# A change to a kernel

A Trainium2 kernel in raw Bass for eight cores. Each change is traced through the code before it is run; then its result is given, and at the end why.

## The inputs

From the reference program:

~~~python
D_MODEL = 1024
BATCH = 16
SEQ = 2048
DEPTH = 2
GRID_W = 64
CTX_LEN = 256
N_EVEN = (DEPTH + 1) // 2
N_ODD = DEPTH // 2
A_WIDTH = D_MODEL // 2
DIFF_HEADS = 4
DIFF_DH = 64
DIFF_VDIM = 2 * DIFF_DH
DIFF_QK = DIFF_HEADS * 2 * DIFF_DH
B_WIDTH = DIFF_HEADS * DIFF_VDIM
EVEN_IN = 3 * A_WIDTH + 2 * DIFF_QK + B_WIDTH
EVEN_MIX = A_WIDTH + B_WIDTH
C_WIDTH = D_MODEL // 2
C_GROUPS = 4
C_GROUP_DIM = C_WIDTH // C_GROUPS
NA_HEADS = 8
NA_DH = 64
D_WIDTH = NA_HEADS * NA_DH
ODD_IN = C_WIDTH + 3 * D_WIDTH
ODD_MIX = C_WIDTH + D_WIDTH
NA_KR_MAX = 8
NA_KC = 16
D_FF = 2816
N_EXPERTS = 8
TOP_K = 2
D_FF_EXPERT = 3584
ROPE_THETA = 10000.0
LN_EPS = 1e-5
RMS_EPS = 1e-5
Q_BLOCK = 128
NEG_INF = -1e30
DEEPNORM_ALPHA = (2 * DEPTH) ** 0.25
DEEPNORM_BETA = (8 * DEPTH) ** -0.25
kernel_name = 'hybrid_diffusion_conv_diffattn_fnet_natten_moe'
def setup_inputs(seed: int = 0) -> dict:
    key = jax.random.key(seed)
    ks = jax.random.split(key, 32)
    d = D_MODEL
    beta = DEEPNORM_BETA
    def nrm(k, shape, scale):
        return jax.random.normal(k, shape, jnp.float32) * scale
    return {
        'x': nrm(ks[0], (BATCH, SEQ, d), 1.0),
        'c': nrm(ks[1], (BATCH, d), 1.0),
        'ctx': nrm(ks[2], (BATCH, CTX_LEN, d), 1.0),
        'c_ctx': nrm(ks[3], (d,), 1.0),
        'w_mod': nrm(ks[4], (DEPTH, d, 6 * d), d ** -0.5),
        'b_mod': nrm(ks[5], (DEPTH, 6 * d), 0.02),
        'ln_g': 1.0 + nrm(ks[6], (DEPTH, 2, d), 0.02),
        'ln_b': nrm(ks[7], (DEPTH, 2, d), 0.02),
        'e_w_in': nrm(ks[8], (N_EVEN, d, EVEN_IN), d ** -0.5),
        'e_conv': nrm(ks[9], (N_EVEN, 3, A_WIDTH), 3 ** -0.5),
        'e_lam_q1': nrm(ks[10], (N_EVEN, DIFF_DH), 0.1),
        'e_lam_k1': nrm(ks[11], (N_EVEN, DIFF_DH), 0.1),
        'e_lam_q2': nrm(ks[12], (N_EVEN, DIFF_DH), 0.1),
        'e_lam_k2': nrm(ks[13], (N_EVEN, DIFF_DH), 0.1),
        'e_subln_g': 1.0 + nrm(ks[14], (N_EVEN, DIFF_VDIM), 0.02),
        'e_w_o': nrm(ks[15], (N_EVEN, EVEN_MIX, d), beta * EVEN_MIX ** -0.5),
        'e_ffn_gate': nrm(ks[16], (N_EVEN, d, D_FF), d ** -0.5),
        'e_ffn_up': nrm(ks[17], (N_EVEN, d, D_FF), d ** -0.5),
        'e_ffn_down': nrm(ks[18], (N_EVEN, D_FF, d), beta * D_FF ** -0.5),
        'o_w_in': nrm(ks[19], (N_ODD, d, ODD_IN), d ** -0.5),
        'o_rpb': nrm(ks[20], (N_ODD, NA_HEADS, 2 * NA_KR_MAX - 1, 2 * NA_KC - 1), 0.1),
        'o_w_o': nrm(ks[21], (N_ODD, ODD_MIX, d), beta * ODD_MIX ** -0.5),
        'o_router': nrm(ks[22], (N_ODD, d, N_EXPERTS), d ** -0.5),
        'o_exp_gate': nrm(ks[23], (N_ODD, N_EXPERTS, d, D_FF_EXPERT), d ** -0.5),
        'o_exp_up': nrm(ks[24], (N_ODD, N_EXPERTS, d, D_FF_EXPERT), d ** -0.5),
        'o_exp_down': nrm(ks[25], (N_ODD, N_EXPERTS, D_FF_EXPERT, d), beta * D_FF_EXPERT ** -0.5),
    }
~~~

## The kernel

This version passes the check below. Parts that the changes do not touch are left out, as marked.

~~~python
import contextlib
import itertools
import math
import numpy as np
import ml_dtypes
import concourse.bass as bass
import concourse.mybir as mybir
from concourse.ap import AP
from concourse.bass_utils import run_bass_kernel_spmd
F32 = mybir.dt.float32
BF16 = mybir.dt.bfloat16
I32 = mybir.dt.int32
# ... lines 13 to 17 left out
D = 1024
L = 2048
LC = 256
TT = L + LC
NT = TT // 128
DEPTH = 2
ALPHA = (2 * DEPTH) ** 0.25
LN_EPS = 1e-5
# ... lines 26 to 28 left out
N_EXP = 8
D_FFE = 3584
GRID_W = 64
CHE = D_FFE // 128
NGRP = CHE // 4
TM = 512
MAXROW = 4096 + TM
class Sched:
# ... lines 37 to 39 left out
        self.ops = []
        self._stack = []
    def op(self, eng, fn, reads=(), writes=(), tile=None, alts=None):
        self.ops.append(dict(eng=eng, fn=fn, reads=tuple(reads), writes=tuple(writes),
                             dma=False, semkey=None, barrier=False, tile=tile, alts=alts))
    def dma(self, queue, fn, reads=(), writes=(), semkey=None, free=False, tile=None, pace=None):
        assert semkey is not None
        self.ops.append(dict(eng=queue, fn=fn, reads=tuple(reads), writes=tuple(writes),
                             dma=True, semkey=semkey, barrier=False, free=free, tile=tile, alts=(fn, fn), pace=pace))
    def capture(self):
        self._stack.append(self.ops)
        self.ops = []
    def end_capture(self):
        c = self.ops
        self.ops = self._stack.pop()
        return c
    def extend_interleaved(self, lists):
        n = max(len(l) for l in lists)
        for i in range(n):
            for l in lists:
                if i < len(l):
                    self.ops.append(l[i])
    def barrier(self, fn):
        self.ops.append(dict(eng="dve", fn=fn, reads=(), writes=(), dma=False, semkey=None,
                             barrier=True))
    def run(self):
        nc = self.nc
        ops = self.ops
# ... lines 68 to 147 left out
                key = ("dma", o["semkey"])
# ... lines 149 to 154 left out
        before = {}
# ... lines 156 to 166 left out
        waited = {e: {} for e in self.ENGS}
# ... lines 168 to 176 left out
                if key[0] == "dma" and issued.get(key, 0) > val and not (o["dma"] and ("dma", o["semkey"]) == key):
                    print("SCHED WARNING: partial DMA-sem wait", key, val, issued[key], "op", i, o["eng"])
            if o["dma"]:
                issued[("dma", o["semkey"])] = sig[i][1]
# ... lines 181 to 187 left out
        with contextlib.ExitStack() as st:
# ... lines 189 to 194 left out
            def make(engname):
                def emit(eng, items, mode):
                    for (i, wl) in items:
                        for key, val in wl:
                            eng.wait_ge(sems[key], val)
                        o = ops[i]
                        fn = o["fn"] if mode == 3 else (o["alts"][mode - 1] if mode else None)
                        s = sig[i]
                        if fn is None and s is None:
                            continue
                        inst = fn(eng) if fn is not None else eng.nop()
                        if s is not None:
                            assert inst is not None, "op %d returned no instruction" % i
                            inst.then_inc(sems[s[0]], s[2])
                def bulk(eng, items, tile):
                    pre = dict(before[tile])
                    for _, wl in items:
                        for key, val in wl:
                            if key[0] == "dma" and sigop[(key, val)] < first[tile]:
                                pre[key] = max(val, pre.get(key, 0))
                    for key, val in pre.items():
                        eng.wait_ge(sems[key], val)
                    ns = sum(1 for i, _ in items if sig[i] is not None)
                    if ns:
                        self.tick(engname, eng).then_inc(sems[("eng", engname)], ns)
                    post = {}
                    for _, wl in items:
                        for key, val in wl:
                            post[key] = max(val, post.get(key, 0))
                    for key, val in post.items():
                        if val > pre.get(key, 0) and key != ("eng", engname):
                            eng.wait_ge(sems[key], val)
                def body(eng):
                    for n_, (tile, grp) in enumerate(itertools.groupby(streams[engname], key=lambda x: ops[x[0]].get("tile"))):
                        items = list(grp)
                        if tile is None:
                            emit(eng, items, 3)
                            continue
                        with eng.register("md_%s_%d" % (engname, n_)) as r:
                            eng.reg_load(r, self.mode_ap(tile))
                            with eng.If_eq(r, 3):
                                emit(eng, items, 3)
                            with eng.Else():
                                with eng.If_eq(r, 2):
                                    emit(eng, items, 2)
                                with eng.Else():
                                    with eng.If_eq(r, 1):
                                        emit(eng, items, 1)
                                    with eng.Else():
                                        if engname == "sp":
                                            emit(eng, items, 0)
                                        else:
                                            bulk(eng, items, tile)
                return body
            block.tensor(make("pe"))
            block.scalar(make("act"))
            block.vector(make("dve"))
            block.gpsimd(make("pool"))
            block.sync(make("sp"))
def host_consts():
# ... lines 255 to 258 left out
    row = (t // GRID_W).astype(np.float32)
# ... lines 260 to 297 left out
def flat_ap(t, offset, dims):
    return AP(t, offset, [list(d) for d in dims])
class K:
    def __init__(self, NB=2, stop=None, dumps=()):
        self.NB = NB
        self.R = NB + 1
# ... lines 304 to 307 left out
        self.S = Sched(nc)
        self.T = {}
        T = self.T
        T["x"] = nc.dram_tensor("x", [NB, L, D], F32, kind="ExternalInput")
        T["c"] = nc.dram_tensor("c", [NB, D], F32, kind="ExternalInput")
        T["ctx"] = nc.dram_tensor("ctx", [NB, LC, D], F32, kind="ExternalInput")
# ... lines 314 to 320 left out
        T["hs"] = nc.dram_tensor("hs", [N_EXP * MAXROW * D * 2], U8, kind="Internal")
# ... lines 322 to 334 left out
        T["modv"] = nc.dram_tensor("modv", [2, self.R, 6144], F32, kind="Internal")
        T["xres"] = nc.dram_tensor("xres", [NB, TT, D], F32, kind="Internal")
# ... lines 337 to 344 left out
    def view(self, off, shape, dt):
        esz = 4 if dt == F32 else 2
        nel = int(np.prod(shape))
        nb = nel * esz
        assert off % 4 == 0 and off + nb <= self.ARENA_BYTES, (off, nb, self.ARENA_BYTES)
        a = self.arena[:, off // 2: (off + nb) // 2]
        if dt == F32:
            a = a.bitcast(F32)
        if len(shape) == 2:
            a = a.rearrange("p (a b) -> p a b", a=shape[0])
        elif len(shape) == 3:
            a = a.rearrange("p (a b c) -> p a b c", a=shape[0], b=shape[1])
        return a
# ... lines 358 to 365 left out
    def phase_barrier(self):
        bt = self.bar_tile
        self.S.barrier(lambda e: e.memset(bt[:, 0:1], 0.0))
    def build(self):
        nc = self.nc
        S = self.S
        self.final_reads = []
        with contextlib.ExitStack() as st:
            self.hfm = st.enter_context(nc.sbuf_tensor("hfm", [128, 8, TT], BF16))
# ... lines 375 to 381 left out
            NG = self.NB * 4
# ... lines 383 to 393 left out
            self.rslot = st.enter_context(nc.sbuf_tensor("rslot", [128, NG, 8], U32))
            self.rp = st.enter_context(nc.sbuf_tensor("rp", [128, NG, 2, 4], F32))
            self.mtf = st.enter_context(nc.sbuf_tensor("mtf", [128, 8, 32], F32))
            self.mtg = st.enter_context(nc.sbuf_tensor("mtg", [128, 4, 32], F32))
            self.mti = st.enter_context(nc.sbuf_tensor("mti", [128, 16, 32], I32))
            self.rpadu = st.enter_context(nc.sbuf_tensor("rpadu", [128, 4, 8], U32))
            self.zt = st.enter_context(nc.sbuf_tensor("zt", [128, 1024], BF16))
# ... lines 401 to 406 left out
            S.dma("sp", lambda e: e.dma_start(out=self.ident[:], in_=T["ident"].ap()), writes=["ident"], semkey="c_ident")
            S.dma("sp", lambda e: e.dma_start(out=self.ones[:], in_=T["ones"].ap()), writes=["ones"], semkey="c_ones")
            S.dma("sp", lambda e: e.dma_start(out=self.trist[:], in_=T["trist"].ap()), writes=["trist"], semkey="c_trist")
# ... lines 410 to 434 left out
    def mod_list(self, i, ngs, offs, obm, omo, bank):
        S, T, R = self.S, self.T, self.R
        ps = self.psum
        nw = len(offs)
        wm = [self.view(o, (8, 512), F32) for o in offs]
# ... lines 440 to 446 left out
            S.dma("sp", lambda e: e.dma_start(out=wm[k], in_=wsrc), writes=[("wm", k)], semkey=("wm", k))
# ... lines 448 to 450 left out
                  writes=[("bmod", k)], semkey=("bmod", k))
        def group(n):
# ... lines 453 to 467 left out
            S.dma("sp", lambda e: e.dma_start(out=T["modv"].ap()[i][:, ng * 512:(ng + 1) * 512], in_=mo[0:R, :]),
                  reads=[("mo", k2)], writes=[("modv", i, ng)], semkey=("modv", k2))
# ... lines 470 to 481 left out
    def phase_mod(self):
        S, T, R, NB = self.S, self.T, self.R, self.NB
        self.phase_barrier()
        cT = self.view(0, (8, R), F32)
        scT = self.scT
        for r in range(R):
            if r < NB:
                src = flat_ap(T["c"], r * D, [[1, 128], [128, 8], [1, 1]])
            else:
                src = flat_ap(T["c_ctx"], 0, [[1, 128], [128, 8], [1, 1]])
            S.dma("sp", lambda e, src=src, r=r: e.dma_start(out=cT[:, :, r:r + 1], in_=src,
                                                          allow_slow_non_contiguous=True),
# ... lines 494 to 500 stand in the diff
        for n_, nm in enumerate(("e_lam_q1", "e_lam_k1", "e_lam_q2", "e_lam_k2")):
# ... lines 502 to 519 left out
        S.dma("sp", lambda e: e.dma_start(out=sm[:, 10:11], in_=flat_ap(T["e_subln_g"], 0, [[1, 128], [1, 1]])),
# ... lines 521 to 528 stand in the diff
        src = flat_ap(T["modv"], (layer * self.R + row) * 6144 + j * 1024, [[0, 128], [1, 1024]])
        self.S.dma("sp", lambda e: e.dma_start(out=slot_ap, in_=src), reads=[("modv", layer, 2 * j), ("modv", layer, 2 * j + 1)],
                   writes=[key], semkey=key)
    def bc_load_ln(self, slot_ap, key, name, layer, s):
        T = self.T
        src = flat_ap(T[name], (layer * 2 + s) * 1024, [[0, 128], [1, 1024]])
        self.S.dma("sp", lambda e: e.dma_start(out=slot_ap, in_=src), writes=[key], semkey=key)
    def modulate_transpose(self, xt, xkey, sc, sckey, sh, shkey, tmp, tmpkey, hb, hbkey, t, banks, h32=None, h32key=None):
        S = self.S
        ps = self.psum
# ... lines 539 to 547 left out
        for half in range(2):
# ... lines 549 to 563 left out
        S = self.S
# ... lines 565 to 569 left out
        ec = self.epsc(LN_EPS)
# ... lines 571 to 579 left out
    def epsc(self, val):
        if not hasattr(self, "_eps"):
            self._eps = {}
        if val not in self._eps:
            col = 16 + len(self._eps)
            ap = self.small[:, col:col + 1]
            self.S.op("dve", lambda e: e.memset(ap, float(val)), writes=[("epsc", col)])
            self._eps[val] = (ap, ("epsc", col))
        return self._eps[val][0]
# ... lines 589 to 592 left out
A_SCR = 36864
# ... lines 594 to 597 left out
A_WB = 126976
# ... lines 599 to 601 left out
    self.bc = [self.view(A_BC + i * 4096, (1024,), F32) for i in range(6)]
    self.work = [self.view(A_WORK + i * 4096, (1024,), F32) for i in range(6)]
    self.hb = [self.view(A_HB + i * 2048, (1024,), BF16) for i in range(2)]
K.common_views = _k_common_views
def _tile_src(self, b, t):
    T = self.T
# ... lines 608 to 610 left out
K.tile_src = _tile_src
# ... lines 612 to 614 left out
    mv = self.small[:, base + 12:base + 16]
    return st, mv
K.stats_views = _stats_views
def _tm_tile(self, b, layer, t, mode, wr_b=None, wo=None):
    S, T = self.S, self.T
    ps = self.psum
    r = t % 2
    X, Y, W = self.work[r], self.work[2 + r], self.work[4 + r]
    kX, kY, kW = ("wX", r), ("wY", r), ("wW", r)
# ... lines 624 to 626 left out
    bc = self.bc
    if mode == "s1" or (mode == "s3" and layer == 0):
        src, rk = self.tile_src(b, t), []
    else:
        src, rk = T["xres"].ap()[b, t * 128:(t + 1) * 128, :], [("xres", b, t)]
    S.dma("sp", lambda e: e.dma_start(out=X, in_=src), reads=rk, writes=[kX], semkey=kX)
# ... lines 633 to 656 left out
        st_, mv = self.stats_views(r)
# ... lines 658 to 661 left out
        ec = self.epsc(LN_EPS)
# ... lines 663 to 679 left out
                  reads=[kY], writes=[("xres", b, t)], semkey=("xres_st", r))
# ... lines 681 to 686 left out
    for half in range(2):
        bank = min(2 * r + half, 2) if (mode == "s3" and layer == 0) else 2 * r + half
        def tr(e, half=half, bank=bank):
# ... lines 690 to 699 left out
K.tm_tile = _tm_tile
def _tm_phase(self, b, layer, mode, wr_b=None, wo=None):
    S = self.S
    kinds = ("ctx", "lat") if (layer == 0) else ("lat",)
    for kind in kinds:
        row = self.NB if kind == "ctx" else b
        tiles = list(range(0, 2)) if kind == "ctx" else list(range(2, NT))
# ... lines 707 to 718 left out
        for i in range(0, len(tiles), 2):
            lists = []
# ... lines 721 to 728 left out
                self.route_group(b, i // 4)
# ... lines 730 to 746 stand in the diff
    S = self.S
# ... lines 748 to 759 left out
K.load_wst = _load_wst
def _precast(self, n):
    S, T = self.S, self.T
# ... lines 763 to 779 left out
K.precast = _precast
def _proj_fm(self, wst, wkeys, t0, size, bank):
    ps = self.psum
# ... lines 783 to 788 left out
K.proj_fm = _proj_fm
def _rsqrt_act(self, out, in_, scale, epsval, rkeys, wkey, tmp, tmpkey):
    S = self.S
    ec = self.epsc(epsval)
# ... lines 793 to 795 left out
K.rsqrt_act = _rsqrt_act
def _merge_lists(self, lists):
    tot = [len(l) for l in lists]
    pos = [0] * len(lists)
# ... lines 800 to 812 left out
K.merge_lists = _merge_lists
# ... lines 814 to 820 left out
    S, T = self.S, self.T
    ps = self.psum
# ... lines 823 to 848 left out
    S.dma("sp", lambda e: e.dma_start(out=ropec, in_=T["ropec"].ap()), writes=["ropec"], semkey="ropec")
    S.dma("sp", lambda e: e.dma_start(out=ropes, in_=T["ropes"].ap()), writes=["ropes"], semkey="ropes")
# ... lines 851 to 891 left out
        l0 = t0 - 256
        co, si = ropec[:, l0:l0 + 512], ropes[:, l0:l0 + 512]
# ... lines 894 to 935 left out
        b1 = c_bank()
# ... lines 937 to 968 left out
K.l0_proj = _l0_proj
NZD = 9
NET = 12
def _l0_attn(self, b):
    S, T = self.S, self.T
    ps = self.psum
# ... lines 975 to 989 left out
    lt = take(2048, (512,), F32)
# ... lines 991 to 1119 left out
    for n in range(NI):
# ... lines 1121 to 1123 left out
        if n in starts:
            si = starts.index(n)
            if si == 17:
# ... lines 1127 to 1132 stand in the diff
            elif si < 18:
                self.precast(1)
        rest(n)
    self.dump("mixattn_b%d" % b, mix[:, 4:8, :], (128, 4, TT), BF16, [("mixa", hd, ti) for hd in range(4) for ti in range(5)])
K.l0_attn = _l0_attn
K.s2_l0 = _s2_l0
# ... lines 1139 to 1141 left out
K.wo_view = _wo_view
def _wo_prefetch(self, b, layer):
    S, T = self.S, self.T
    wo = self.wo_view(layer)
    wname = "e_w_o" if layer == 0 else "o_w_o"
    S.dma("pool", lambda e: e.dma_start(out=wo[:, :, :], in_=T[wname].ap()[0].rearrange("(k p) n -> p k n", p=128)),
          writes=[("wo", b, layer)], semkey="wo", free=True, pace="pe")
K.wo_prefetch = _wo_prefetch
def _s3(self, b, layer):
    S, T = self.S, self.T
    ps = self.psum
    self.phase_barrier()
    self.common_views()
    mix = self.mix
    wo = self.wo_view(layer)
# ... lines 1157 to 1162 stand in the diff
        N = [bc[3], bc[4]]
        idf = self.view(A_HB, (128,), F32)
        fo = A_HB + 512
        fm = [self.view(fo + i * 32, (8,), F32) for i in range(10)]
        fg, fb = fm[0], fm[1]
    else:
        N = [self.view(63488 + i * 4096, (1024,), F32) for i in range(2)]
        W = [self.view(122880 + i * 4096, (1024,), F32) for i in range(2)]
# ... lines 1171 to 1173 left out
        self.hb8 = [self.view(A_SCR + 10240 + i * 2048, (1024,), BF16) for i in range(8)]
    def xload(i):
# ... lines 1176 to 1178 left out
        if layer == 0:
            src, rk = self.tile_src(b, t), []
        else:
            src, rk = T["xres"].ap()[b, t * 128:(t + 1) * 128, :], [("xres", b, t)]
        S.dma("sp", lambda e: e.dma_start(out=X[i % 3], in_=src), reads=rk, writes=[("tX", i % 3)], semkey=("tX", i % 3))
# ... lines 1184 to 1191 left out
    if layer == 0:
        for k_, (nm, off, rk) in enumerate((("ln_g", 0, []), ("ln_b", 0, []),
                                            ("modv", self.NB * 6144 + 4096, [("modv", 0, 8), ("modv", 0, 9)]), ("modv", self.NB * 6144 + 3072, [("modv", 0, 6), ("modv", 0, 7)]),
# ... lines 1195 to 1201 stand in the diff
            S.op("dve", lambda e, sc=sc, Bk=Bk: e.tensor_tensor(out=Bk, in0=fb, in1=sc, op=ALU.mult), reads=[("fm", 1), ("fm", 2 + 2 * kd)], writes=[("fm", 7 + 2 * kd)])
            S.op("dve", lambda e, sh=sh, Bk=Bk: e.tensor_tensor(out=Bk, in0=Bk, in1=sh, op=ALU.add), reads=[("fm", 7 + 2 * kd), ("fm", 3 + 2 * kd)], writes=[("fm", 7 + 2 * kd)])
# ... lines 1204 to 1208 left out
    def mmA(i):
        t = tiles[i]
        for n_ in range(2):
# ... lines 1212 to 1215 left out
                return ins
# ... lines 1217 to 1223 stand in the diff
            S.op("dve", lambda e, n_=n_, bank=bank: e.tensor_tensor(out=y[:, n_ * 512:(n_ + 1) * 512], in0=ps[:, bank, :], in1=g[:, n_ * 512:(n_ + 1) * 512], op=ALU.mult),
                 reads=[("ps", bank), kg], writes=[kY])
        S.op("dve", lambda e: e.scalar_tensor_tensor(out=y, in0=X[i % 3], scalar=ALPHA, in1=y, op0=ALU.mult, op1=ALU.add),
             reads=[("tX", i % 3), kY], writes=[kY])
        st_, mv = self.stats_views(i % 2)
        sk = ("lnstats", i % 2)
        for hf in range(2):
            S.op("dve", lambda e, hf=hf: e.bn_stats(out=st_[:, hf, :], in_=y[:, hf * 512:(hf + 1) * 512]), reads=[kY], writes=[(sk, hf)])
        S.op("dve", lambda e: e.bn_aggr(out=mv[:, 0:2], in_=st_[:, :, :]), reads=[(sk, 0), (sk, 1)], writes=[(sk, "mv")])
    def actA(i):
        st_, mv = self.stats_views(i % 2)
        sk = ("lnstats", i % 2)
        ec = self.epsc(LN_EPS)
        S.op("act", lambda e: e.activation(out=mv[:, 2:3], in_=mv[:, 1:2], func=AF.Ln, bias=ec, scale=1.0),
             reads=[(sk, "mv"), self.eps_key(LN_EPS)], writes=[(sk, "ln")])
        S.op("act", lambda e: e.activation(out=mv[:, 3:4], in_=mv[:, 2:3], func=AF.Exp, scale=-0.5), reads=[(sk, "ln")], writes=[(sk, "rstd")])
# ... lines 1240 to 1246 stand in the diff
        S.op("act", lambda e: e.activation(out=N[i % 2], in_=y, func=AF.Identity, bias=nmr, scale=mv[:, 3:4]),
# ... lines 1248 to 1258 stand in the diff
            S.op("dve", lambda e: e.tensor_tensor(out=w, in0=w, in1=bc[4], op=ALU.add), reads=[kW, ("bc", 4)], writes=[kW])
    def tr(i):
        src, ks = (N[i % 2], ("tN", i % 2)) if layer == 0 else (W[i % 2], ("tW", i % 2))
        for half in range(2):
# ... lines 1263 to 1271 left out
        for half in range(2):
# ... lines 1273 to 1289 left out
    def logits(i):
        lt = tiles[i] - 2
# ... lines 1292 to 1295 left out
        S.op("pe", mm, reads=[("thT", i % 2, 0), ("thT", i % 2, 1), "wr32"], writes=[("ps", 3)])
# ... lines 1297 to 1302 stand in the diff
        if ok(s_ - 1):
# ... lines 1304 to 1324 left out
        if ok(s_):
# ... lines 1326 to 1338 stand in the diff
    if layer == 0:
        self.dump("hfm2_l%d_b%d" % (layer, b), self.hfm[:, :, :], (128, 8, TT), BF16, self.hfm_keys(0, TT))
K.s3 = _s3
def _router_tile(self, h32, hkey, wr_b, lt, junk, junkkey, r):
    S = self.S
    ps = self.psum
# ... lines 1345 to 1349 left out
    for half in range(2):
        bank = 4 + 2 * r + half
        def trl(e, half=half, bank=bank):
# ... lines 1353 to 1362 left out
        n_ = 0
# ... lines 1364 to 1370 left out
K.router_tile = _router_tile
def _bcast_last(ap, n):
    return ap.unsqueeze(2).to_broadcast([ap.shape[0], ap.shape[1], n])
def _moe_init(self):
    S = self.S
    S.op("dve", lambda e: e.memset(self.rmask[:, :, :], 1.0), writes=["rmask"])
    S.op("dve", lambda e: e.memset(self.rmask[:, :, 0:1], 0.0), reads=["rmask"], writes=["rmask"])
    for e_ in range(N_EXP):
        S.op("dve", lambda e, e_=e_: e.memset(self.ebase[:, e_:e_ + 1], float(e_ * MAXROW)), writes=[("ebase", e_)])
    S.op("dve", lambda e: e.tensor_copy(out=self.rpos[:, :], in_=self.ebase[:, :]),
         reads=[("ebase", e_) for e_ in range(N_EXP)], writes=["rpos"])
# ... lines 1382 to 1389 stand in the diff
    S.op("dve", lambda e: e.tensor_scalar(out=pf, in0=self.rpos[:, :], scalar1=ps[:, 4, 0:1], scalar2=None, op0=ALU.add),
         reads=["rpos", ("ps", 4)], writes=["rpad"])
# ... lines 1392 to 1397 stand in the diff
            S.dma("pool", lambda e, j=j, e_=e_: e.indirect_dma_start(
                T["hs"].ap().bitcast(BF16).rearrange("(r d) -> r d", d=D), bass.IndirectOffsetOnAxis(ap=pu[:, j, e_:e_ + 1], axis=0), self.zt[:, :], None),
# ... lines 1400 to 1405 stand in the diff
    ps = self.psum
    G = b * 4 + g
# ... lines 1408 to 1437 left out
    tot, inc, pos = self.rtot, self.rinc, self.rpos
# ... lines 1439 to 1449 left out
    S.op("dve", lambda e: e.tensor_tensor(out=inc[:, :, :], in0=oh[:, :, :, :].rearrange("p k t e -> p (k t) e"),
# ... lines 1451 to 1462 stand in the diff
    f, g_, ti = self.mtf, self.mtg, self.mti
# ... lines 1464 to 1480 left out
    ex, rw = g_[:, 1, :], g_[:, 2, :]
# ... lines 1482 to 1501 left out
    def emit(slot, src, srck, mul, add):
# ... lines 1503 to 1512 stand in the diff
    S.op("dve", lambda e: e.tensor_scalar(out=zz, in0=zz, scalar1=self.rpos[:, 7:8], scalar2=None, op0=ALU.mult), reads=["mzz", "rpos"], writes=["mzz"])
# ... lines 1514 to 1519 stand in the diff
# ... lines 1520 to 1528 left out
    for e_ in range(N_EXP):
# ... lines 1530 to 1535 left out
def _moe(self):
    S, T = self.S, self.T
# ... lines 1538 to 1544 stand in the diff
    hid = self.view(o, (CHE, 512), BF16)
# ... lines 1546 to 1568 left out
    hsk = [("hs", G, k, t) for G in range(self.NB * 4) for k in range(2) for t in range(4)]
    def loads_g(i, gr):
        w = wg[(i * NGRP + gr) % 3]
        S.dma("sp", lambda e: dyn(e, 1 + gr, i, T["wgub"], 128 * 16384, lambda a: e.dma_start(
            out=w.rearrange("p a b c -> p (a b c)").bitcast(U8), in_=a.rearrange("(p f) -> p f", p=128))),
              tile=i, reads=[("mtt", 1 + gr), ("mtt", 15)] + pck, writes=[("mwg", (i * NGRP + gr) % 3)], semkey=("mwg", (i * NGRP + gr) % 3))
    def loads_d(i, n_):
        S.dma("sp", lambda e: dyn(e, 8 + n_, i, T["wdnb"], 128 * CHE * 1024, lambda a: e.dma_start(
            out=wd[n_].rearrange("p a b -> p (a b)").bitcast(U8), in_=a.rearrange("(p f) -> p f", p=128))),
              tile=i, reads=[("mtt", 8 + n_), ("mtt", 15)] + pck, writes=[("mwd", n_)], semkey=("mwd", n_))
# ... lines 1579 to 1585 stand in the diff
            for s_ in range(4):
# ... lines 1587 to 1642 left out
        S.op("dve", lambda e, s_=s_: e.memset(yo[s_], 0.0), writes=[("myo", s_, 0), ("myo", s_, 1)])
# ... lines 1644 to 1649 stand in the diff
    loads_d(0, 1)
# ... lines 1651 to 1666 left out
def _combine(self):
    S, T = self.S, self.T
    self.phase_barrier()
    NBUF = 6
# ... lines 1671 to 1675 left out
    bufs = []
# ... lines 1677 to 1683 left out
    tiles = [(b, lt) for b in range(self.NB) for lt in range(16)]
    mvs = [self.mtf[:, i:i + 1, :].rearrange("p a b -> p (a b)") for i in range(NBUF)]
    def loads(n):
        b, lt = tiles[n]
        r = n % NBUF
        X, Y1, Y2, Z = bufs[r]
        G, t4 = b * 4 + lt // 4, lt % 4
        S.dma("sp", lambda e: e.dma_start(out=X, in_=T["xres"].ap()[b, 256 + lt * 128:256 + (lt + 1) * 128, :]), writes=[("cX", r)], semkey=("cX", r))
        for k, Y in ((0, Y1), (1, Y2)):
# ... lines 1693 to 1707 stand in the diff
        S.op("dve", lambda e: e.scalar_tensor_tensor(out=Z, in0=X, scalar=ALPHA, in1=Z, op0=ALU.mult, op1=ALU.add),
             reads=[("cX", r), ("cZ", r)], writes=[("cZ", r)])
# ... lines 1710 to 1740 stand in the diff
    S, T = self.S, self.T
    ps = self.psum
    self.phase_barrier()
# ... lines 1744 to 1753 left out
    X = [take(4096, (1024,), F32) for _ in range(2)]
    Y = [take(4096, (1024,), F32) for _ in range(2)]
    W = [take(4096, (1024,), F32) for _ in range(2)]
# ... lines 1757 to 1759 left out
    NG = NCF // 2
# ... lines 1761 to 1855 left out
    for ti, (t0, size) in enumerate(TOK_TILES):
        bo = 2 if ti == 0 else 5
        for c in range(NCF):
# ... lines 1859 to 1870 left out
            if c % 2 == 1:
# ... lines 1872 to 1877 stand in the diff
                bank = 4 + n_
# ... lines 1879 to 1888 left out
            if s_ == size // 128 - 1:
# ... lines 1890 to 1896 stand in the diff
K.ffn_l0 = _ffn_l0
def _precast_ffn(self, n):
    S, T = self.S, self.T
    for _ in range(n):
# ... lines 1901 to 1904 left out
        if i < NCF // 2:
            S.dma("pool", lambda e, i=i: e.dma_start(out=T["wfgub"].ap()[i].rearrange("p (a b) -> (p a) b", b=2048),
                                                     in_=T["wfgu"].ap()[i].rearrange("p (a b) -> (p a) b", b=2048)),
                  writes=[("wfgub", i)], semkey="pf", free=True, pace="pe")
        else:
            q = i - NCF // 2
            S.dma("pool", lambda e, q=q: e.dma_start(out=T["wfdb"].ap()[q].rearrange("p (a b) -> (p a) b", b=1408),
                                                     in_=T["wfd"].ap()[q].rearrange("p (a b) -> (p a) b", b=1408)),
                  writes=[("wfdb", q)], semkey="pf", free=True, pace="pe")
# ... lines 1914 to 2121 left out
    def mul(n):
        u = units[n]
        if u["ra"] is None:
            return
        es = n % 4
        tb = u["j"] % 2
        rows = list(range(u["ra"], u["ra"] + u["nr"]))
        segs = []
        for kind, sel in (("F", [r for r in rows if r < 4]), ("I", [r for r in rows if 4 <= r <= 28]), ("F", [r for r in rows if r > 28])):
            if sel:
                segs.append((kind, sel[0], len(sel)))
        for kind, r0, nr in segs:
            c0 = (r0 - u["ra"]) * 64
            uu = r0 - 2 * u["kb"]
            tab, off = (TF[tb], (uu + 6) * 64) if kind == "F" else (TI[tb], (uu + 3) * 64)
            assert off >= 0 and off + nr * 64 <= (896 if kind == "F" else 576)
            S.op("dve", lambda e, c0=c0, nr=nr, tab=tab, off=off: e.tensor_tensor(
                out=E[es][:, :, c0:c0 + nr * 64], in0=E[es][:, :, c0:c0 + nr * 64], in1=tab[:, :, off:off + nr * 64], op=ALU.mult),
                reads=[("E", es), ("T" + kind, tb)], writes=[("E", es)])
# ... lines 2141 to 2251 left out
~~~

## The check

Each version is built for the chip and then run in the instruction-level simulator with its race detector on. The run must end, and the outputs must be finite and agree with the reference within bounds. A version can fail by a data race, a semaphore race, a deadlock, NaN or inf, wrong values, a read of memory that it has not written, or a refusal by the build. The simulator fills memory that was never written with NaN and refuses most reads of bytes that still belong to an earlier tile.

## Change 1, to the kernel above

~~~diff
--- before.py
+++ after.py
@@ -494,7 +494,7 @@
                   writes=[("cT", r)], semkey="cT")
         S.op("act", lambda e: e.activation(out=scT[:, :, :], in_=cT[:, :, :], func=AF.Silu),
              reads=[("cT", r) for r in range(R)], writes=["scT"])
-        ml = self.mod_list(0, [0, 1, 2, 3], [4096 + j * 16384 for j in range(4)], 69632, 73728, 7)
+        ml = self.mod_list(0, list(range(12)), [4096 + j * 16384 for j in range(4)], 69632, 143360, 7)
         S.ops.extend(ml[0])
         sm = self.small
         lq = self.view(1024, (4, 64), F32)
@@ -521,8 +521,9 @@
               writes=["gsc0"], semkey="gsc0")
         S.op("dve", lambda e: e.tensor_scalar(out=sm[:, 9:10], in0=sm[:, 10:11], scalar1=1.0 - LAM_INIT0, scalar2=None, op0=ALU.mult),
              reads=["gsc0"], writes=["gsc"])
-        for l in ml[1:]:
+        for l in ml[1:5]:
             S.ops.extend(l)
+        self.ml = ml[5:]
         self.dump("small", sm[:, :], (128, 64), F32, ["gsc", "neglam"])
     def bc_load(self, slot_ap, key, layer, row, j):
         T = self.T
@@ -730,17 +731,17 @@
 K.tm_phase = _tm_phase
 def _s1(self, b):
     S = self.S
-    self.phase_barrier()
+    if b > 0:
+        if self.stop and self.stop.startswith("l0"):
+            self.phase_barrier()
+            self.common_views()
+            self.tm_phase(b, 0, "s1")
+        return
     self.common_views()
-    if b > 0:
-        self.tm_phase(b, 0, "s1")
-        return
     S.capture()
     self.tm_phase(b, 0, "s1")
     main = S.end_capture()
-    mods = self.mod_list(0, list(range(4, 12)), [j * 16384 for j in range(4)], 65536, 69632, 7)
-    S.ops.extend(mods[0])
-    self.merge_lists([[[o] for o in main], mods[1:]])
+    self.merge_lists([[[o] for o in main], self.ml])
 K.s1 = _s1
 TOK_TILES = [(0, 256)] + [(256 + i * 512, 512) for i in range(4)]
 def _load_wst(self, dst, dkey, wap, col0, ncols=128, swap=False):
@@ -1127,6 +1128,7 @@
                 self.wo_prefetch(b, 0)
             if b == 0:
                 if si < 8:
+                    self.zero_first(si)
                     self.precast_ffn(2)
                 elif si % 2 == 0:
                     self.precast(1)
@@ -1157,6 +1159,11 @@
     bc = self.bc
     X = [self.work[i] for i in range(3)]
     Y = [self.work[3 + i] for i in range(3)]
+    if layer == 0:
+        Y += [self.view(143360 + i * 4096, (1024,), F32) for i in range(3)]
+    elif b == 1:
+        Y += [self.view(131584 + i * 4096, (1024,), F32) for i in range(2)]
+    NY = len(Y)
     tiles = list(range(0 if layer == 0 else 2, NT))
     NTL = len(tiles)
     if layer == 0:
@@ -1195,7 +1202,7 @@
                                             ("modv", b * 6144 + 4096, [("modv", 0, 8), ("modv", 0, 9)]), ("modv", b * 6144 + 3072, [("modv", 0, 6), ("modv", 0, 7)]))):
             S.dma("sp", lambda e, k_=k_, nm=nm, off=off: e.dma_start(out=fm[k_].unsqueeze(2), in_=flat_ap(T[nm], off, [[1, 128], [128, 8], [1, 1]]),
                                                                     allow_slow_non_contiguous=True),
-                  reads=rk, writes=[("fm", k_)], semkey=("fm", k_))
+                  reads=rk, writes=[("fm", k_)], semkey=("cout", k_))
         for kd in range(2):
             sc, sh, Gk, Bk = fm[2 + 2 * kd], fm[3 + 2 * kd], fm[6 + 2 * kd], fm[7 + 2 * kd]
             S.op("dve", lambda e, sc=sc, Gk=Gk: e.tensor_tensor(out=Gk, in0=fg, in1=sc, op=ALU.mult), reads=[("fm", 0), ("fm", 2 + 2 * kd)], writes=[("fm", 6 + 2 * kd)])
@@ -1217,7 +1224,7 @@
             S.op("pe", mmo, reads=[("wo", b, layer)], writes=[("ps", bank)])
     def dveA(i):
         t = tiles[i]
-        y, kY = Y[i % 3], ("tY", i % 3)
+        y, kY = Y[i % NY], ("tY", i % NY)
         g, kg = (bc[5], ("bc", 5)) if t < 2 else (bc[0], ("bc", 0))
         for n_ in range(2):
             bank = 4 + 2 * (i % 2) + n_
@@ -1240,7 +1247,7 @@
     def norm(i):
         st_, mv = self.stats_views(i % 2)
         sk = ("lnstats", i % 2)
-        y, kY = Y[i % 3], ("tY", i % 3)
+        y, kY = Y[i % NY], ("tY", i % NY)
         nmr = self.nmr[:, i % 2:i % 2 + 1]
         S.op("dve", lambda e: e.scalar_tensor_tensor(out=nmr, in0=mv[:, 0:1], scalar=-1.0, in1=mv[:, 3:4], op0=ALU.mult, op1=ALU.mult),
              reads=[(sk, "mv"), (sk, "rstd")], writes=[(sk, "nmr")])
@@ -1248,11 +1255,11 @@
              reads=[kY, (sk, "rstd"), (sk, "nmr")], writes=[("tN", i % 2)])
     def dveB(i):
         t = tiles[i]
-        y, kY, n, kN = Y[i % 3], ("tY", i % 3), N[i % 2], ("tN", i % 2)
+        y, kY, n, kN = Y[i % NY], ("tY", i % NY), N[i % 2], ("tN", i % 2)
         S.op("dve", lambda e: e.tensor_tensor(out=y, in0=n, in1=bc[1], op=ALU.mult), reads=[kN, ("bc", 1)], writes=[kY])
         S.op("dve", lambda e: e.tensor_tensor(out=y, in0=y, in1=bc[2], op=ALU.add), reads=[kY, ("bc", 2)], writes=[kY])
         S.dma("sp", lambda e: e.dma_start(out=T["xres"].ap()[b, t * 128:(t + 1) * 128, :], in_=y),
-              reads=[kY], writes=[("xres", b, t)], semkey=("xres_st", i % 3))
+              reads=[kY], writes=[("xres", b, t)], semkey=(("xres_st", i % NY) if i % NY < 3 else ("cX", i % NY)))
         if layer == 1:
             w, kW = W[i % 2], ("tW", i % 2)
             S.op("dve", lambda e: e.tensor_tensor(out=w, in0=y, in1=bc[3], op=ALU.mult), reads=[kY, ("bc", 3)], writes=[kW])
@@ -1297,6 +1304,32 @@
         S.op("dve", lambda e: e.tensor_copy(out=self.rlg[:, lt % 4, :], in_=ps[:, 3, 0:8]), reads=[("ps", 3)], writes=[("rlg", lt % 4)])
         if lt % 4 == 3:
             self.route_group(b, lt // 4)
+    merged = layer == 1 and b == 0 and self.NB > 1
+    if merged:
+        x1 = [self.view(131584 + i * 4096, (1024,), F32) for i in range(2)]
+        h1 = [self.view(161024 + i * 2048, (1024,), BF16) for i in range(2)]
+        c1 = [bc[5], self.view(156928, (1024,), F32)]
+    def s1_load(u):
+        if u in (0, 2):
+            row = self.NB if u == 0 else b + 1
+            for q, j in ((0, 1), (1, 0)):
+                src = flat_ap(T["modv"], row * 6144 + j * 1024, [[0, 128], [1, 1024]])
+                S.dma("sp", lambda e, q=q, src=src: e.dma_start(out=c1[q], in_=src), writes=[("b1", q)], semkey=("bmod", q))
+        S.dma("sp", lambda e: e.dma_start(out=x1[u % 2], in_=self.tile_src(b + 1, u)), writes=[("x1", u % 2)], semkey=("wm", u % 2))
+    def s1_dve(u):
+        xx, kx = x1[u % 2], ("x1", u % 2)
+        S.op("dve", lambda e: e.tensor_tensor(out=xx, in0=xx, in1=c1[0], op=ALU.mult), reads=[kx, ("b1", 0)], writes=[kx])
+        S.op("dve", lambda e: e.tensor_tensor(out=h1[u % 2], in0=xx, in1=c1[1], op=ALU.add), reads=[kx, ("b1", 1)], writes=[("h1", u % 2)])
+    def s1_tr(u):
+        for half in range(2):
+            def tr1(e, half=half):
+                for kk in range(4):
+                    k = half * 4 + kk
+                    ins = e.matmul(ps[:, 3, kk * 128:(kk + 1) * 128], h1[u % 2][:, k * 128:(k + 1) * 128], self.ident[:, :], start=True, stop=True)
+                return ins
+            S.op("pe", tr1, reads=[("h1", u % 2), "ident"], writes=[("ps", 3)])
+            S.op("act", lambda e, half=half: e.copy(out=self.hfm[:, half * 4:(half + 1) * 4, u * 128:(u + 1) * 128], in_=ps[:, 3, :].rearrange("p (a b) -> p a b", a=4)),
+                 reads=[("ps", 3)], writes=[("hfm", u, half)])
     def step(s_):
         def ok(i):
             return 0 <= i < NTL
@@ -1326,13 +1359,20 @@
             actA(s_)
             if (layer == 1 or b == 1) and s_ % 3 == 1:
                 self.precast(1)
+        if merged:
+            if 0 <= s_ - 1 < NT:
+                s1_dve(s_ - 1)
+            if 0 <= s_ - 2 < NT:
+                s1_tr(s_ - 2)
+            if s_ < NT:
+                s1_load(s_)
     if b == 0 and layer == 0:
         S.capture()
     for s_ in range(NTL + 4):
         step(s_)
     if b == 0 and layer == 0:
         main = S.end_capture()
-        mods = self.mod_list(1, list(range(12)), [A_SCR, A_WB, A_WB + 16384], (53248, 71680), 159744, 3)
+        mods = self.mod_list(1, list(range(12)), [A_SCR, A_WB], (53248, 71680), 159744, 3)
         S.ops.extend(mods[0])
         self.merge_lists([[[o] for o in main], mods[1:]])
     self.dump("xres_l%d_b%d" % (layer, b), T["xres"].ap()[b], (TT, D), F32, [("xres", b, t) for t in tiles])
@@ -1382,8 +1422,8 @@
     for i in range(32):
         S.op("dve", lambda e, i=i: e.memset(self.iot[:, i:i + 1], float(i)), writes=[("iot", i)])
     S.op("dve", lambda e: e.memset(self.zt[:, :], 0.0), writes=["zfill"])
-def _pad_rows(self):
-    S, T = self.S, self.T
+def _pad_index(self):
+    S = self.S
     ps = self.psum
     S.op("pe", lambda e: e.matmul(ps[:, 4, 0:1], self.trist[:, :], self.ones[:, 0:1], start=True, stop=True), reads=["trist", "ones"], writes=[("ps", 4)])
     pf = self.rtot[:, :, 0:1].rearrange("p a b -> p (a b)")
@@ -1392,6 +1432,10 @@
     pu = self.rpadu
     for j in range(4):
         S.op("dve", lambda e, j=j: e.tensor_scalar(out=pu[:, j, :], in0=pf, scalar1=float(j * 128), scalar2=None, op0=ALU.add), reads=["rpad"], writes=[("rpu", j)])
+K.pad_index = _pad_index
+def _pad_rows(self):
+    S, T = self.S, self.T
+    pu = self.rpadu
     self.padk = []
     for e_ in range(N_EXP):
         for j in range(4):
@@ -1400,6 +1444,12 @@
                 reads=[("rpu", j), "zfill"], writes=[("pad", e_, j)], semkey=("scat", e_ % 2, j))
             self.padk.append(("pad", e_, j))
 K.pad_rows = _pad_rows
+def _zero_first(self, q):
+    S, T = self.S, self.T
+    hz = flat_ap(T["hs"], q * MAXROW * D * 2, [[4 * 2 * D, 128], [2 * D, 4], [1, 2 * D]]).bitcast(BF16)
+    src = self.zt[:, :].unsqueeze(1).to_broadcast([128, 4, 1024])
+    S.dma("sp", lambda e: e.dma_start(out=hz, in_=src), reads=["zfill"], writes=[("hsz", q)], semkey="hsz", free=True, pace="pe")
+K.zero_first = _zero_first
 K.moe_init = _moe_init
 def _route_group(self, b, g):
     S, T = self.S, self.T
@@ -1451,12 +1501,13 @@
                                           in1=tot[:, :, :].rearrange("p e k -> p k e"), op=ALU.mult), reads=["rtot", ("roh", 0), ("roh", 1), "rinc"], writes=["rinc"])
     S.op("dve", lambda e: e.tensor_reduce(out=self.rslf[:, :], in_=inc[:, :, :], axis=AX.X, op=ALU.add), reads=["rinc"], writes=["rslf"])
     S.op("dve", lambda e: e.tensor_copy(out=self.rslot[:, G, :], in_=self.rslf[:, :]), reads=["rslf"], writes=[("rslot", G)])
+    hz = [("hsz", q) for q in range(N_EXP)] if G == 0 else []
     for k in range(2):
         for t in range(4):
             hb = self.hb8[(2 + g * 4 + t) % 8]
             S.dma("pool", lambda e, k=k, t=t, hb=hb: e.indirect_dma_start(
                 T["hs"].ap().bitcast(BF16).rearrange("(r d) -> r d", d=D), bass.IndirectOffsetOnAxis(ap=self.rslot[:, G, k * 4 + t:k * 4 + t + 1], axis=0), hb, None),
-                reads=[("hb8", (2 + g * 4 + t) % 8), ("rslot", G)], writes=[("hs", G, k, t)], semkey=("scat", G % 2, k * 4 + t))
+                reads=[("hb8", (2 + g * 4 + t) % 8), ("rslot", G)] + hz, writes=[("hs", G, k, t)], semkey=("scat", G % 2, k * 4 + t))
 K.route_group = _route_group
 def _moe_table(self):
     S = self.S
@@ -1503,10 +1554,6 @@
         S.op("dve", lambda e: e.tensor_scalar(out=v, in0=src, scalar1=float(mul), scalar2=float(add), op0=ALU.mult, op1=ALU.add),
              reads=[srck], writes=["mtv"])
         S.op("dve", lambda e: e.tensor_copy(out=ti[:, slot, :], in_=v), reads=["mtv"], writes=[("mtt", slot)])
-    for gr in range(NGRP):
-        emit(1 + gr, ex, "mex", NGRP * 128 * 16384, gr * 128 * 16384)
-    for n_ in range(2):
-        emit(8 + n_, ex, "mex", 2 * 128 * CHE * 1024, n_ * 128 * CHE * 1024)
     nz, zz = h_[:, 2, :], h_[:, 3, :]
     S.op("dve", lambda e: e.tensor_scalar(out=nz, in0=h_[:, 0, :], scalar1=1.0, scalar2=None, op0=ALU.min), reads=["mth"], writes=["mnz"])
     S.op("dve", lambda e: e.tensor_scalar(out=zz, in0=nz, scalar1=-1.0, scalar2=1.0, op0=ALU.mult, op1=ALU.add), reads=["mnz"], writes=["mzz"])
@@ -1514,6 +1561,11 @@
     S.op("dve", lambda e: e.tensor_tensor(out=rw, in0=rw, in1=nz, op=ALU.mult), reads=["mrw", "mnz"], writes=["mrw"])
     S.op("dve", lambda e: e.tensor_tensor(out=rw, in0=rw, in1=zz, op=ALU.add), reads=["mrw", "mzz"], writes=["mrw"])
     emit(10, rw, "mrw", D * 2, 0)
+    self.pad_index()
+    for gr in range(NGRP):
+        emit(1 + gr, ex, "mex", NGRP * 128 * 16384, gr * 128 * 16384)
+    for n_ in range(2):
+        emit(8 + n_, ex, "mex", 2 * 128 * CHE * 1024, n_ * 128 * CHE * 1024)
     dl = g_[:, 1, 8:16]
     S.op("dve", lambda e: e.tensor_tensor(out=dl, in0=end, in1=n, op=ALU.subtract), reads=["mt", "mex"] + [("mtt", 8 + n_) for n_ in range(2)], writes=["mdl"])
     S.op("dve", lambda e: e.scalar_tensor_tensor(out=dl, in0=dl, scalar=float(TM), in1=self.ebase[:, :], op0=ALU.mult, op1=ALU.subtract),
@@ -1538,7 +1590,6 @@
     ps = self.psum
     self.precast(10000)
     self.phase_barrier()
-    self.pad_rows()
     self.moe_table()
     NTM = self.NTM
     o = 0
@@ -1579,7 +1630,7 @@
     def load_h(i):
         S.dma("pool", lambda e: dyn(e, 10, i, T["hs"], TM * D * 2, lambda a: e.dma_start(
             out=hg[i % 2][:, :, :].bitcast(U8), in_=a.rearrange("(s p d) -> p s d", p=128, d=2 * D))),
-              reads=[("mtt", 10)] + hsk + self.padk, writes=[("mhg", i % 2)], semkey=("mhg", i % 2))
+              reads=[("mtt", 10)] + hsk + (self.padk if i else []), writes=[("mhg", i % 2)], semkey=("mhg", i % 2))
     def trans(i, k2, tile=None):
         bank = 6 + k2 % 2
         def tr(e):
@@ -1644,6 +1695,7 @@
     for eg in ("pe", "act", "dve", "sp"):
         S.op(eg, lambda e: e.nop(), reads=md)
     load_h(0)
+    self.pad_rows()
     for gr in range(3):
         loads_g(0, gr)
     loads_d(0, 0)
@@ -1693,15 +1745,22 @@
             S.dma("pool", lambda e, k=k, Y=Y: e.indirect_dma_start(
                 Y, None, T["ys"].ap()[:, :], bass.IndirectOffsetOnAxis(ap=self.rslot[:, G, k * 4 + t4:k * 4 + t4 + 1], axis=0)),
                 reads=[], writes=[("cY", k, r)], semkey=("cY", k, r))
-    def comp(n):
+    ec = self.epsc(LN_EPS)
+    def mulA(n):
         b, lt = tiles[n]
         r = n % NBUF
         X, Y1, Y2, Z = bufs[r]
         G, t4 = b * 4 + lt // 4, lt % 4
-        p1, p2 = self.rp[:, G, 0, t4:t4 + 1], self.rp[:, G, 1, t4:t4 + 1]
+        p1 = self.rp[:, G, 0, t4:t4 + 1]
+        S.op("act", lambda e: e.mul(out=Y1, in_=Y1, mul=p1), reads=[("cY", 0, r)], writes=[("cY", 0, r)])
+    def dveA(n):
+        b, lt = tiles[n]
+        r = n % NBUF
+        X, Y1, Y2, Z = bufs[r]
+        G, t4 = b * 4 + lt // 4, lt % 4
+        p2 = self.rp[:, G, 1, t4:t4 + 1]
         mv = mvs[r]
         st_ = mv[:, 0:12].rearrange("p (a b) -> p a b", a=2)
-        S.op("act", lambda e: e.mul(out=Y1, in_=Y1, mul=p1), reads=[("cY", 0, r)], writes=[("cY", 0, r)])
         S.op("dve", lambda e: e.scalar_tensor_tensor(out=Y2, in0=Y2, scalar=p2, in1=Y1, op0=ALU.mult, op1=ALU.add),
              reads=[("cY", 0, r), ("cY", 1, r)], writes=[("cY", 1, r)])
         S.op("dve", lambda e: e.tensor_tensor(out=Z, in0=Y2, in1=bcs[2 + b], op=ALU.mult), reads=[("cY", 1, r), ("cbc", 2 + b)], writes=[("cZ", r)])
@@ -1710,31 +1769,45 @@
         for hf in range(2):
             S.op("dve", lambda e, hf=hf: e.bn_stats(out=st_[:, hf, :], in_=Z[:, hf * 512:(hf + 1) * 512]), reads=[("cZ", r)], writes=[("cst", r, hf)])
         S.op("dve", lambda e: e.bn_aggr(out=mv[:, 12:14], in_=st_), reads=[("cst", r, 0), ("cst", r, 1)], writes=[("cmv", r)])
-        ec = self.epsc(LN_EPS)
+    def actA(n):
+        r = n % NBUF
+        mv = mvs[r]
         S.op("act", lambda e: e.activation(out=mv[:, 14:15], in_=mv[:, 13:14], func=AF.Ln, bias=ec, scale=1.0), reads=[("cmv", r)], writes=[("cln", r)])
         S.op("act", lambda e: e.activation(out=mv[:, 15:16], in_=mv[:, 14:15], func=AF.Exp, scale=-0.5), reads=[("cln", r)], writes=[("crs", r)])
+    def norm(n):
+        r = n % NBUF
+        Z = bufs[r][3]
+        mv = mvs[r]
         S.op("dve", lambda e: e.scalar_tensor_tensor(out=mv[:, 16:17], in0=mv[:, 12:13], scalar=-1.0, in1=mv[:, 15:16], op0=ALU.mult, op1=ALU.mult),
              reads=[("cmv", r), ("crs", r)], writes=[("cnm", r)])
         S.op("act", lambda e: e.activation(out=Z, in_=Z, func=AF.Identity, bias=mv[:, 16:17], scale=mv[:, 15:16]),
              reads=[("cZ", r), ("crs", r), ("cnm", r)], writes=[("cZ", r)])
+    def dveB(n):
+        b, lt = tiles[n]
+        r = n % NBUF
+        Z = bufs[r][3]
         S.op("dve", lambda e: e.tensor_tensor(out=Z, in0=Z, in1=bcs[0], op=ALU.mult), reads=[("cZ", r), ("cbc", 0)], writes=[("cZ", r)])
         S.op("dve", lambda e: e.tensor_tensor(out=Z, in0=Z, in1=bcs[1], op=ALU.add), reads=[("cZ", r), ("cbc", 1)], writes=[("cZ", r)])
         S.dma("sp", lambda e: e.dma_start(out=T["out"].ap()[b, lt * 128:(lt + 1) * 128, :], in_=Z), reads=[("cZ", r)], writes=[("out", b, lt)],
               semkey=("cout", r))
         self.final_reads.append(("out", b, lt))
     N = len(tiles)
-    for n in range(min(4, N)):
+    for n in range(4):
         loads(n)
-    for i in range(0, N, 2):
-        lists = []
-        for n in (i, i + 1):
-            S.capture()
-            comp(n)
-            lists.append(S.end_capture())
-        S.extend_interleaved(lists)
-        for n in (i + 4, i + 5):
-            if n < N:
-                loads(n)
+    mulA(0)
+    for n in range(N + 1):
+        if n >= 1:
+            norm(n - 1)
+        if n + 1 < N:
+            mulA(n + 1)
+        if n < N:
+            dveA(n)
+        if n >= 1:
+            dveB(n - 1)
+        if n < N:
+            actA(n)
+        if n + 4 < N:
+            loads(n + 4)
 K.combine = _combine
 NCF = D_FF // 128
 def _ffn_l0(self, b):
@@ -1872,6 +1945,7 @@
                 loads_g(gn + 4)
                 gn += 1
             advance(3.44 * size / 512)
+        self.precast(1 + b)
         for s_ in range(size // 128):
             t = t0 // 128 + s_
             for n_ in range(2):
@@ -1890,7 +1964,6 @@
                 for q in range(4):
                     loads_d(ti + 1, q)
             advance(9.46)
-        self.precast(1 + b)
     advance(1000.0)
     self.dump("xres5_b%d" % b, T["xres"].ap()[b], (TT, D), F32, [("xres", b, t) for t in range(2, NT)])
     self.dump("hfm5_b%d" % b, self.hfm[:, :, :], (128, 8, TT), BF16, self.hfm_keys(0, TT))
~~~

### Trace

1. The diff in order.
   - phase_mod: 12 mod groups, `omo` moved to 143360, four groups emitted, the rest kept in `self.ml`.
   - `_s1`: no barrier for b=0, nothing for b=1 in a full run.
   - `_l0_attn`: `zero_first(si)`, si 0..7.
   - `_s3`: `NY` Y buffers, store semkeys `("cX", 3..5)`, fm semkeys `("cout", k_)`, a merged s1 for batch 1 on bank 3, two `wm` slots.
   - Routing: `pad_index` split from `pad_rows`; the `hsz` zero fill; scatters of G=0 wait for it.
   - moe_table: emit order. `_moe`: `pad_rows` after `load_h(0)`, which drops `padk`.
   - `_combine`: staged pipeline. ffn: `precast(1+b)` moved up.

2. Do the mod buffers meet s1's without the barrier? wm covers 4096..69632. The old s1 call put obm at 65536 and omo at 69632, so each spans 4096 bytes at most if packed. Now obm is 69632..73728 and omo starts at 143360. The passing s1 ran beside mod buffers reaching about 73728; six bc, six work and two hb take 53248 bytes, and 73728+53248 = 126976 = `A_WB`. The `A_` offsets are left out, but the packing fits. cT at 0 and lq at 1024 lie below 4096. `bc_load` reads `("modv", 0, 2*j)` and `2*j+1`; j=0,1 needs groups 0..3, which `ml[1:5]` emits. This assumes one list per group after `ml[0]`, as the old `mods[1:]` merge suggests.

3. Layer 0 s3 buffers. Y extras take 143360..155648. For b=0 the mod weights formerly held 143360..159744; the new offsets 36864..53248 and 126976..143360 end exactly where Y begins, and omo is 159744. For `i % 6` = 5 the store uses `("cX", 5)`; combine uses that key from the same queue later, after its barrier. dveA(i+6) writes key `("tY", i%6)` and so is held for store i. The fm loads have k_ 0..5, six separate cout keys, one DMA each per call.

4. The merged s1, layer 1 and b=0: NTL=16, steps s_=0..19.
   - s_=0: s1_load(0). s_=1: s1_dve(0), s1_load(1). s_=2: s1_dve(1), s1_tr(0), s1_load(2).
   - At u=2 c1 is reloaded with row b+1; s1_dve(1), the last ctx use, is listed before it and reads `("b1", q)`, so the reload waits.
   - s_=19 runs s1_tr(17), so all 18 tiles finish.
   - Scale is j=1, shift j=0; s3's fm loads use 4096 as scale and 3072 as shift without adding one, the same convention.
   The modv reads carry no keys. SP waited for layer 0 groups 0..3 in the first s1, so these bytes landed.

5. Are the merged buffers free? x1 131584..139776, c1[1] 156928..161024, h1 161024..165120. W ends at 131072, N at 71680, hb8 at 63488. bc[5] serves only t<2 in dveA, which layer 1 never has. The wo and router views are left out; no printed line overlaps. hfm is written here; the printed layer 1 s3 writes xres, W and hb8, and no printed line reads hfm.

6. Bank 3 is shared with logits. tr1 writes `("ps", 3)`, ACT copies it; logits writes the same key and DVE copies it. Keys order PE, ACT and DVE on that bank. Each tr1 matmul fills 128 columns with start=True over 128 partitions; clearing written-bits leaves finished data, as the Trainium skill's PSUM page states, and no group accumulates. Operands are bf16 in SBUF, output fp32: legal.

7. zero_first shapes: destination `[[8192,128],[2048,4],[1,2048]]` bytes becomes [128,4,1024] bf16, 512 rows at q*4608 rows. Source is zt broadcast to the same shape; a source may repeat. zt is written by moe_init's `zfill`; its call site is left out. Eight calls share `hsz`, and G=0 reads all eight keys, so the wait is for the full 128, not partial. Later scatters follow on pool behind that wait.

8. Can load_h(0) read unwritten rows? Tile 0 is the first 512 rows of its expert. Rows above the count were zeroed by `hsz`, and hsk covers the tokens. No NaN there. load_h(1) still reads padk.

9. Can pad_rows write while load_h(0) reads? The pad keys are not read by load_h(0), and pads are issued after it on pool. The Trainium skill's DMA page says two DMAs on one queue are not ordered. Pads start at the expert's count and go 512 rows on. With 2*2048 tokens and two choices there are 8192 rows over 8 experts, about 1024 each; pads of expert 0 then touch rows near 1024..1535, outside 0..511. An overlap needs a first expert with fewer than 512 rows, a skew of more than half on some core. Even then zeros meet zeros. The suspicion stays open as data-dependent.

10. Semaphores of the pads: `("scat", e_ % 2, j)` repeats scatter keys. load_h(0) on pool waits for every hsk first, so no earlier increment is in flight when pads add to it; load_h(1) waits for the totals.

11. moe_table: the moved emits read `ex`. Between old and new place only nz, zz, rw, `emit(10, rw, ...)` and `pad_index` run; none writes `mex`. `dl` overwrites g_[:,1,8:16] after mtt 8 and 9. pad_index writes rtot column 0 and bank 4, under keys; lines that could put `n` in rtot are left out.

12. Combine, 32 tiles, NBUF 6. n=0: mulA(1), dveA(0), actA(0), loads(4). n=1: norm(0), mulA(2), dveA(1), dveB(0), actA(1), loads(5). n=2 loads(6) into slot 0 after dveA(0) read X and Y2; keys hold it. dveA(6) writes `cZ` 0 after the store of tile 0. mulA(n+1) always follows its loads. n=32 does norm(31), dveB(31). Column 16 of mv is keyed `cnm`; nothing is lost. The ffn `precast` move only shifts DRAM casts already keyed.

13. The riskiest access is the read of hs by load_h(0) beside the pad scatters; the counts near 1024 keep them in different rows, and `hz` closes the unwritten-byte question. Next are the unseen wo view and moe_init site. No certain fault follows from the printed lines, so the forecast is a pass, with a data race as the chief alternative.

Verdict before the run: it passes the check (chance of passing: 72 in 100).

### Result

The version failed with a data race.

~~~text
RaceCondition: Single-core race (core 0)
WRITE(hs) without proper synchronization with prior op READ(hs) that updates s117 to 16, but this WRITE only waited on s117 >= 0. Both are SDMA packets (numbered per (queue, engine) ring, over the whole run, in the order their producers registered them): prior is packets on SWDGE queue 0 (qPoolDynamic) engines 0,1,2,3,4,5,6,7,8,9,10,11,12,13,14,15 (#199 on engine 0); current is packet #200 on SWDGE queue 0 (qPoolDynamic) engine 0: one is a single packet on engine 0 and the other is sprayed over several engines, of which that one is not known to move, alone, the bytes both touch, so no ring pos [cut]
Prior Instruction I-103574 :  PL DMACopy out=[dt.uint8@hfm_set+16384:[[36864, 128], [2048, 4], [1, 2048]], R64[Pool_bcreg0_lo:Pool_bcreg0_hi]] in=[dt.uint8@hs_set:R[Pool_dyn1][[2048, 128], [262144, 4], [1, 2048]], R64[Pool_bcreg0_lo:Pool_bcreg0_hi]] queue=qPoolDynamic mode=Copy oob_is_err=True cce_op=AluOpType.bypass single_packet=False ant_dge_precooked=False  update:S[s117]+=16
Current Instruction I-103577 :  PL DMACopy out=[dt.bfloat16@hs_set:[[1024, 36864], [1, 1024]]] in=[dt.bfloat16@zt_set:[[1024, 128], [1, 1024]], dt.uint32@rpadu_set:[[32, 128], [1, 1]], R[Pool_last_index]] queue=qPoolDynamic mode=Copy oob_is_err=True cce_op=AluOpType.bypass single_packet=False ant_dge_precooked=False  update:S[s100]+=16
~~~

## Trying a fix

Step 9 names this pair. I-103574 is load_h(0), which updates s117 by 16; I-103577, the first pad scatter (index `[32, 128], [1, 1]`), waits only for s117 >= 0. The packet line is cut. Every pad must wait for ("mhg", 0) at 16, whatever the counts; load_h(0) still precedes the pads.

~~~diff
--- before.py
+++ after.py
@@ -1442,5 +1442,5 @@
             S.dma("pool", lambda e, j=j, e_=e_: e.indirect_dma_start(
                 T["hs"].ap().bitcast(BF16).rearrange("(r d) -> r d", d=D), bass.IndirectOffsetOnAxis(ap=pu[:, j, e_:e_ + 1], axis=0), self.zt[:, :], None),
-                reads=[("rpu", j), "zfill"], writes=[("pad", e_, j)], semkey=("scat", e_ % 2, j))
+                reads=[("rpu", j), "zfill", ("mhg", 0)], writes=[("pad", e_, j)], semkey=("scat", e_ % 2, j))
             self.padk.append(("pad", e_, j))
 K.pad_rows = _pad_rows
~~~

The key ("mhg", 0) is written by load_h(0), listed just before the pads, so Pool waits for its 16 before the first scatter into hs. No cycle arises: load_h(0) needs no pad key. load_h(2) already depends on the pads through `padk`, as load_h(1) does. No buffer or semaphore is added. The remaining risk is a second fault, hidden behind this one, in the unseen layouts or the new combine. Chance of passing: 84 in 100.

The patched version passed the check.

The run confirms that waiting for `("mhg", 0)` removes the reported race and that no second fault shows; the patched version was not run on a chip. The patch cures the fault for the check. The new wait stands before the first pad scatter, not before the first scatter into `hs`: the scatters of `_route_group` come earlier. It gives up the overlap of the pads with `load_h(0)`, yet the load still precedes them without waiting for them. `load_h(i)` for later tiles keeps its `padk` wait, so the code shows no further place to mend.

## Why change 1 failed

The check asks that a write be ordered after an earlier read of the same bytes; its message prints the scatter's output as all 36864 rows (8 × 4608). Expected row counts do not excuse a missing wait. Before the change, the pads were issued first and `load_h(0)` read every key in `self.padk`; that read held the order. With `(self.padk if i else [])` and the pads moved behind the load, neither operation names a key that the other writes.

By the printed code the chip's data is likely unharmed (not run). `load_h(0)` takes 512 rows of an expert, and pads begin at that expert's end in `rpos`. Rows of those 512 above the count already hold zeros from `_zero_first`, which the G = 0 scatters wait for through `hz`, so an overlap writes zeros over zeros. Either order yields the same bytes.

On a chip. Only the checker objects to this; by the code and the pages no harm to the result on a chip follows (not run).

The trace in hindsight. Step 9 met the exact pair, then let the case go as "data-dependent" because the experts hold about 1024 rows. It argued as if the runtime rows of an indirect scatter were known in advance. The printed `_pad_rows` passes the whole `T["hs"].ap()` with an offset tensor, so nothing static bounds the write. The check counts a write that is not ordered after an earlier read of the same bytes as a failure, whatever values the bytes hold.

Its statement that two DMAs on one queue are not ordered holds for this pair. Within one ring a later packet's write does come after an earlier packet's read, but the load is spread over 16 engines and nothing is ordered across engines.

Step 10 looked only at earlier increments of the `scat` semaphores, never at a wait of the pads on the load. Step 13 then repeated the row-count argument for the riskiest access. The zeros-over-zeros remark in step 9 was sound, but it bears on the chip and not on this check. Step 3 worked only the case of six Y buffers; batch 1 of layer 1 has five and the merged call three.

To carry over. When a scatter with runtime row indices is moved behind a read of the same DRAM tensor, check that a key or wait orders the write after the read's completion, unless all the packets concerned share one ring, where the write already follows the read. In this checker neither expected row counts nor equal bytes excuse a missing wait.
